# A change to a kernel

A Trainium2 kernel in raw Bass. Each change is traced through the code before it is run; then its result is given, and at the end why.

## The inputs

From the reference program:

~~~python
D_MODEL = 1024
BATCH = 1
SEQ = 512
DEPTH = 2
CHUNK = 64
Q_BLOCK = 128
NORM_EPS = 1e-6
ROPE_THETA = 500000.0
A_HEADS = 8
A_KV_HEADS = 2
A_HEAD_DIM = 64
IDX_HEADS = 4
IDX_DIM = 64
TOPK_MAX = 256
ROT_DIM = A_HEAD_DIM // 4
B_HEADS = 8
B_HEAD_DIM = 64
B_LEFT_CHUNKS = 8
B_MAX_REL = 128
C_HEADS = 4
C_HEAD_DIM = 128
C_CONV = 4
A_WIDTH = A_HEADS * A_HEAD_DIM
A_KV_WIDTH = A_KV_HEADS * A_HEAD_DIM
B_WIDTH = B_HEADS * B_HEAD_DIM
C_WIDTH = C_HEADS * C_HEAD_DIM
BRANCH_WIDTH = 512
N_BRANCH = 3
IN_SPLITS = (A_WIDTH, A_KV_WIDTH, A_KV_WIDTH, IDX_HEADS * IDX_DIM, IDX_DIM, IDX_HEADS, A_WIDTH,
             B_WIDTH, B_WIDTH, B_WIDTH, B_WIDTH,
             C_WIDTH, C_WIDTH, C_WIDTH, C_HEADS, C_HEADS, C_WIDTH, C_WIDTH,
             N_BRANCH * D_MODEL)
IN_WIDTH = sum(IN_SPLITS)
kernel_name = 'hybrid_dsa_chunkattn_mlstm_block'
_drawn_inputs = setup_inputs
def setup_inputs(seed: int = 0) -> dict:
    key = jax.random.key(seed)
    ks = jax.random.split(key, 13)
    f32 = jnp.float32
    x = jax.random.normal(ks[0], (BATCH, SEQ, D_MODEL), f32)
    norm_g = 1.0 + 0.01 * jax.random.normal(ks[1], (DEPTH, D_MODEL), f32)
    w_in = jax.random.normal(ks[2], (DEPTH, D_MODEL, IN_WIDTH), f32) * D_MODEL ** -0.5
    b_in = 0.01 * jax.random.normal(ks[3], (DEPTH, IN_WIDTH), f32)
    f_bias = jax.random.uniform(ks[4], (DEPTH, C_HEADS), f32, 3.0, 6.0)
    conv_w = jax.random.normal(ks[5], (DEPTH, C_CONV, 2 * C_WIDTH), f32) * C_CONV ** -0.5
    conv_b = 0.01 * jax.random.normal(ks[6], (DEPTH, 2 * C_WIDTH), f32)
    rel_bias = 0.1 * jax.random.normal(ks[7], (DEPTH, B_HEADS, 2 * B_MAX_REL + 1), f32)
    c_norm_w = 1.0 + 0.01 * jax.random.normal(ks[8], (DEPTH, C_WIDTH), f32)
    w_branch = jax.random.normal(ks[9], (DEPTH, N_BRANCH, BRANCH_WIDTH, D_MODEL), f32) * BRANCH_WIDTH ** -0.5
    w_out = jax.random.normal(ks[10], (DEPTH, D_MODEL, D_MODEL), f32) * D_MODEL ** -0.5
    final_g = 1.0 + 0.01 * jax.random.normal(ks[11], (D_MODEL,), f32)
    return {'x': x, 'norm_g': norm_g, 'w_in': w_in, 'b_in': b_in, 'f_bias': f_bias, 'conv_w': conv_w,
            'conv_b': conv_b, 'rel_bias': rel_bias, 'c_norm_w': c_norm_w, 'w_branch': w_branch,
            'w_out': w_out, 'final_g': final_g}
def setup_inputs(seed=0):
    import zlib
    import numpy as np
    out = dict(_drawn_inputs(seed))
    spreads = {}
    factors = {'norm_g': 4.762, 'conv_b': 8.0, 'rel_bias': 8.0, 'c_norm_w': 8.0, 'final_g': 5.656}
    for name, (base, spread) in spreads.items():
        noise = np.random.default_rng([zlib.crc32(name.encode()), seed]).standard_normal(out[name].shape)
        drawn = base * np.exp(spread * noise) if base else spread * noise
        out[name] = __import__('jax').numpy.asarray(drawn.astype(out[name].dtype))
    for name, factor in factors.items():
        out[name] = (out[name] * factor).astype(out[name].dtype)
    return out
~~~

## The kernel

This version passes the check below. Parts that the changes do not touch are left out, as marked.

~~~python
from contextlib import ExitStack
import concourse.bass as bass
from concourse import mybir
F32 = mybir.dt.float32
F32R = mybir.dt.float32r
BF16 = mybir.dt.bfloat16
ALU = mybir.AluOpType
ACT = mybir.ActivationFunctionType
P = 128
DEPTH, SEQ, D = 2, 512, 1024
NT = SEQ // P
DC = D // P
HEADS, HD = 8, 64
IDX_HEADS = 4
PROBS = 4
TOPK = 128
CH = 4
BR = 4
EPS = 1e-6
NEG = -1.0e30
INADMISSIBLE = -1.0e38
TAKEN = -3.0e38
U_IQ, U_IK, U_SMALL, U_AK, U_AV, U_AQ = 0, 2, 3, 4, 5, 6
U_BQ, U_BK, U_BV, U_CQ, U_CK, U_CV, U_AZ, U_BZ, U_CO, U_CZ = 10, 14, 18, 22, 26, 30, 34, 38, 42, 46
PROJ = 50
MIX = DC * 6
UNITS = PROJ + MIX + DC
U_OUT = PROJ + MIX
PASSES = 3 * DC
XG_UNITS = 3
FREE = 1
SLOTS = 2
RAW = 4
RAW_USES = [(UNITS - s + RAW - 1) // RAW for s in range(RAW)]
C_GATE, C_NORM, C_CONVB, C_CONVW, C_CNORM, C_FBIAS, PCOLS = PROJ, 74, 82, 90, 122, 126, 128
K_ID, K_CHUNK, K_CAUSAL, K_COS, K_SIN, KCOLS, K_SEL = 0, 128, 256, 384, 896, 1408, 1408
INDEX_AT = {12: 2, 14: 3}
CUT = ("cut", None)
ROUNDS = {8: 4, 9: 4, 10: 4, 11: 4, 12: 2, 13: 2, 14: 2, 15: 2, 16: 2}
STACK_AT = {}
for n, step in ((2, ("aq_hi", 1)), (4, ("aq_lo", 1)), (9, ("aq_hi", 2)), (11, ("aq_lo", 2)), (17, ("aq_hi", 3)), (19, ("aq_lo", 3)),
                (25, ("bq_hi", 0)), (26, ("bk_hi", 0)), (27, ("bq_lo", 0)), (28, ("bk_lo", 0))):
    STACK_AT[n] = [step]
for h in range(1, HEADS):
    for n, kind in ((28, "bq_hi"), (29, "bk_hi"), (29, "bq_lo"), (30, "bk_lo")):
        STACK_AT.setdefault(n + 4 * h, []).append((kind, h))
def schedule():
    seq = []
    flying = []
    def push(n):
        seq.append(CUT)
        if n is not None:
            seq.append(("scores", n))
        flying.append(n)
        mlstm = any(m is not None and m >= 64 for m in flying[-5:])
        for back, kind in ((1, "exp"), (2, "turn_p"), (3, "values")) if mlstm else ((2, "exp"), (4, "turn_p"), (5, "values")):
            if len(flying) >= back and flying[-back] is not None:
                seq.append((kind, flying[-back]))
    def flush():
        for _ in range(4):
            push(None)
        flying.clear()
    def units(a, b):
        seq.extend(("unit", u) for u in range(a, b))
    def index(t):
        for h in range(IDX_HEADS):
            seq.extend((CUT, ("index", (t, h))))
    def topk(t, a=0, b=TOPK // 8):
        seq.append(("topk", (t, a, b)))
# ... lines 70 to 176 left out
    for step in steps:
# ... lines 178 to 193 left out
            groups = [[]]
        else:
            groups[-1].append(step)
    return seq + [step for g in groups for step in g]
SEQUENCE = schedule()
def order(*kinds):
    steps = [s for s in SEQUENCE if s[0] in kinds]
    return {s: n for n, s in enumerate(steps)}, len(steps)
SCORE_USE, SCORE_USES = order("index", "scores")
SPARE_USE, SPARE_USES = order("turn_iw", "turn_v", "z_a", "z_b", "z_c", "turn_c", "out_gate")
SPARE_USES += 2
ITEMS = 80
GROUPS = 24
ROPE, ROPES = order("rope")
STACK_HI, STACKS = order("iq_hi", "ik_hi", "ak_hi", "aq_hi", "bq_hi", "bk_hi")
STACK_LO, _ = order("iq_lo", "ik_lo", "ak_lo", "aq_lo", "bq_lo", "bk_lo")
DVE_STEPS = 259
def item(n):
    if n < 32:
        return "a", n % HEADS, n // HEADS
    if n < 64:
        return "b", (n - 32) // NT, n % NT
    return "c", (n - 64) // NT, n % NT
def group(n):
    return (n // 4, n % 4, 4) if n < 64 else (n // 2 - 16, n % 2, 2)
def evacs(l, n):
    return l * (PROJ - 1) + (n + 1 if n < U_SMALL else n)
def build(nc, x_in, w_full, w_mix, params_in, rel_in, gains_in, consts_in, out, x_kept):
    ctx = ExitStack()
    with ctx:
        cursor = [(nc.sbuf_base + 63) // 64 * 64]
        def at(name, shape, dt, offset):
            return nc.alloc_sbuf_tensor_at(name, shape, dt, offset=offset)
        def region(size):
            a = cursor[0]
            cursor[0] += (size + 31) // 32 * 32
            assert cursor[0] <= nc.sbuf_usable_end, cursor[0]
            return a
        def sb(name, shape, dt=F32):
            size = mybir.dt.size(dt)
            for s in shape[1:]:
                size *= s
            return at(name, shape, dt, region(size))
        ROW = SEQ * 4
# ... lines 238 to 250 left out
        w_raw = sb("w_raw", [P, RAW, DC, P])
        w_hi = sb("w_hi", [P, SLOTS, DC, P], F32R)
        w_lo = sb("w_lo", [P, SLOTS, DC, P], F32R)
# ... lines 254 to 281 left out
        MASK_AT = {1: 0, 2: 256, 3: 640}
# ... lines 283 to 286 left out
        SUM_AT = [0, 512, 896, 1152]
# ... lines 288 to 300 left out
        prob_t = sb("prob_t", [P, 2, SEQ])
# ... lines 302 to 326 left out
        def psum(name):
            return ctx.enter_context(nc.psum_tensor(name, [P, SEQ], F32))
# ... lines 329 to 331 left out
        ps_o = psum("ps_o")
        spare = psum("spare")
        def sem(name):
            return ctx.enter_context(nc.semaphore(name))
# ... lines 336 to 339 left out
        w_hi_done, split_full, acc_full = sem("w_hi_done"), sem("split_full"), sem("acc_full")
# ... lines 341 to 345 left out
        spare_full, spare_free = sem("spare_full"), sem("spare_free")
# ... lines 347 to 349 left out
        score_full, score_free = sem("score_full"), [sem("score_free0"), sem("score_free1")]
        max_ready, prob_ready = sem("max_ready"), sem("prob_ready")
        turn_full, turn_free = sem("turn_full"), [sem("turn_free0"), sem("turn_free1")]
        out_full, out_free = sem("out_full"), sem("out_free")
# ... lines 354 to 356 left out
        og_used, var_ready, dev_ready, normed = sem("og_used"), sem("var_ready"), sem("dev_ready"), sem("normed")
# ... lines 358 to 362 left out
        chain, chain_mix, chain_out = sem("chain"), sem("chain_mix"), sem("chain_out")
        x_kept_s, x_back_s = sem("x_kept"), sem("x_back")
        stack_hi, stack_ready = sem("stack_hi"), sem("stack_ready")
        held = {"pe": sem("pe_held"), "dve": sem("dve_held"), "pool": sem("pool_held")}
        def hold(eng, name):
            eng.sem_inc(held[name], 1)
        block = ctx.enter_context(nc.Block())
        @block.sync
        def _(sp):
            sp.dma_start(ident, consts_in[:, K_ID:K_ID + P]).then_inc(consts_in_s[0], 16)
            for c in range(0, DC, 2):
                sp.dma_start(stage[:, :, c * P:(c + 2) * P], x_in[:, c * P:(c + 2) * P].rearrange("(t p) d -> p t d", p=P))\
                    .then_inc(x_in_s[c // 2], 16)
                if c == 0:
                    sp.dma_start(gains[:], gains_in).then_inc(consts_in_s[2], 16)
            def load(l, u, slot, source, nk, back=RAW):
                sp.wait_ge(split_full, l * UNITS + u + (RAW + 1 - back))
                sp.dma_start(w_raw[:, slot, 0:nk, :], source).then_inc(raw_full[slot], 16)
            def full(n):
                return w_full[bass.ds(n, 1), :, :].rearrange("a p (k c) -> (a p) k c", c=P)
            for l in range(DEPTH):
                sp.wait_ge(par_done, l * 3 + FREE)
                sp.dma_start(par_next[:], params_in[bass.ds(l, 1), :, :].rearrange("a p c -> (a p) c")).then_inc(params_in_s, 16)
                for u in range(2):
                    load(l, u, u, full(l * 82 + u), DC, back=2)
                for u in range(2, PROJ):
# ... lines 389 to 392 left out
                    if u == 46:
                        sp.wait_ge(score_full, l * SCORE_USES + SCORE_USE[("scores", 63)] + 1)
                        sp.dma_start(xT[:, :, :].rearrange("p c n -> p (c n)"), x_kept).then_inc(x_back_s, 16)
                with sp.Fori(0, DC // 2) as i:
# ... lines 397 to 412 left out
        def _(pool):
            pool.memset(ones[:], 1.0).then_inc(ones_ready, 1)
            pool.memset(pad[:], 0.0).then_inc(ones_ready, 1)
            pool.memset(decay_r[:].bitcast(F32), 0.0).then_inc(ones_ready, 1)
            pool.sem_inc(split_full, RAW)
            for free in (*acc_free, spare_free, *score_free, *turn_free, out_free, mix_f, mix_ready, par_done):
                pool.sem_inc(free, FREE)
            def split(l, u, slot, raw, nk):
                pool.wait_ge(w_hi_done, l * UNITS + u + 1)
                pool.tensor_tensor(w_lo[:, slot, 0:nk, :], w_raw[:, raw, 0:nk, :], w_hi[:, slot, 0:nk, :].bitcast(F32),
                                   ALU.subtract).then_inc(split_full, 1)
            for l in range(DEPTH):
                for u in range(3):
                    split(l, u, u % SLOTS, u, DC)
                for c in range(1, DC, 2):
                    pool.wait_ge(h_hi_ready, l * DC + c + 1)
                    pool.tensor_tensor(h_lo[:, c, :], pad[:, 1, 3:3 + SEQ], h_hi[:, c, :].bitcast(F32), ALU.subtract).then_inc(h_odd, 1)
                with pool.Fori(0, (PROJ - 3) // RAW) as i:
                    for b in range(3, RAW + 3):
                        split(l, i * RAW + b, b % SLOTS, b % RAW, DC)
# ... lines 433 to 441 left out
        def _(pe):
# ... lines 443 to 454 left out
            pe.transpose(spare[:, 0:P], ident, ident).then_inc(acc_full, SLOTS)
            def product(l, u, slot, uses, hi, lo, nk, first=0, to=PASSES, per_chunk=None):
                if first == 0:
                    pe.wait_ge(w_hi_done, l * UNITS + u + 1)
                    pe.wait_ge(acc_free[slot], l * (UNITS // 2) + uses + FREE)
                for i in range(first, min(to, 3 * nk)):
                    if i == 2 * nk:
                        pe.wait_ge(split_full, l * UNITS + u + (RAW + 1))
                    k = i // 2 if i < 2 * nk else i - 2 * nk
                    if per_chunk and i < 2 * nk and i % 2 == 0:
# ... lines 465 to 469 left out
            def use_spare(l, step):
                pe.wait_ge(spare_free, l * SPARE_USES + SPARE_USE[step] + 2 + FREE)
            def norm_sum(n):
                pe.wait_ge(spare_free, n * SPARE_USES + FREE)
                pe.wait_ge(sq_ready, n + 1)
                for t in range(NT):
                    last = pe.matmul(spare[:, t:t + 1], norm[:, t * P:(t + 1) * P], ones[:, 0:1], start=True, stop=True)
                last.then_inc(spare_full, 1)
            def norm_spread(n):
                pe.wait_ge(spread_ready, n + 1)
                pe.matmul(spare[:, :], ones[:, 0:P], turn[:, :], start=True, stop=True).then_inc(spare_full, 1)
            def scores_bank(l, step):
                use = SCORE_USE[step]
                pe.wait_ge(score_free[use % 2], l * (SCORE_USES // 2) + use // 2 + FREE)
                return ps_s[use % 2]
            for l in range(DEPTH):
                for kind, n in SEQUENCE:
                    step = (kind, n)
                    if kind == "passes":
                        n, first, to = n
                        product(l, n, n % 2, n // 2, h_hi if n >= XG_UNITS else xg_hi, h_lo if n >= XG_UNITS else xg_lo, DC, first, to,
                                (lambda k: pe.wait_ge(xg_ready, l * DC + k + 1)) if n == 0 else
                                (lambda k: pe.wait_ge((h_even, h_odd)[k % 2], l * (DC // 2) + k // 2 + 1)) if n == XG_UNITS else None)
# ... lines 493 to 518 left out
                    elif kind == "scores":
# ... lines 520 to 534 left out
                        else:
# ... lines 536 to 540 left out
                            pe.matmul(bank[:, t * P:w], ident_b[:, :], causal_b[:, :], start=False, stop=True).then_inc(score_full, 1)
                            pe.wait_ge(turn_free[n % 2], l * (ITEMS // 2) + n // 2 + FREE)
                            pe.wait_ge(conv_done, l * 2 * CH + 2 * CH)
                            for s in range(t + 1):
                                last = pe.matmul(ps_t[n % 2][:, s * P:(s + 1) * P], ck[:, h, s * P:(s + 1) * P],
                                                 cq[:, h, t * P:w], start=True, stop=True)
                            last.then_inc(turn_full, 1)
                    elif kind == "turn_p":
                        branch, h, t = item(n)
                        if branch != "c":
                            pe.wait_ge(turn_free[n % 2], l * (ITEMS // 2) + n // 2 + FREE)
                            pe.wait_ge(prob_ready, l * ITEMS + n + 1)
                            for s in range(t + 1):
                                last = pe.transpose(ps_t[n % 2][:, s * P:(s + 1) * P], prob[:, n % PROBS, s * P:(s + 1) * P], ident)
                            last.then_inc(turn_full, 1)
                    elif kind == "values":
                        branch, h, t = item(n)
                        pe.wait_ge(turn_free[n % 2], l * (ITEMS // 2) + n // 2 + 1 + FREE)
                        g, place, size = group(n)
                        if place == 0:
                            pe.wait_ge(out_free, l * GROUPS + g + FREE)
                        if branch != "c":
                            pe.wait_ge(spare_free, l * SPARE_USES + SPARE_USE[("turn_v", U_AV if branch == "a" else U_CQ - 1)] + 3 + FREE)
                            v, f = (av, h // BR * HD) if branch == "a" else (bv, h * HD)
                            for s in range(t + 1):
                                last = pe.matmul(ps_o[:, place * HD:(place + 1) * HD], prob_t[:, n % 2, s * P:(s + 1) * P],
                                                 v[:, s, f:f + HD], start=(s == 0), stop=(s == t))
                        else:
                            pe.wait_ge(spare_free, l * SPARE_USES + SPARE_USE[("turn_v", U_AZ - 1)] + 3 + FREE)
                            pe.wait_ge(ones_col, l + 1)
                            for s in range(t + 1):
                                last = pe.matmul(ps_o[:, place * 2 * P:place * 2 * P + P + 1], prob_t[:, n % 2, s * P:(s + 1) * P],
                                                 cv[:, s, h, :], start=(s == 0), stop=(s == t))
                        last.then_inc(out_full, 1)
                    elif kind in ("z_a", "z_b", "z_c"):
                        use_spare(l, step)
                        if kind == "z_c":
                            pe.wait_ge(normed, l + 1)
                        else:
                            pe.wait_ge(out_free, l * GROUPS + (8 if kind == "z_a" else 16) + FREE)
                        for t in range(NT):
                            last = pe.transpose(spare[:, t * P:(t + 1) * P], att[kind[2]][:, t, n * P:(n + 1) * P], ident)
                        last.then_inc(spare_full, 1)
                    elif kind == "turn_c":
                        use_spare(l, step)
                        pe.wait_ge(floor_ready, l + 1)
                        hold(pe, "pe")
# ... lines 588 to 604 left out
                product(l, U_OUT, 0, U_OUT // 2, merged_hi, merged_lo, DC, per_chunk=
                        lambda k: pe.wait_ge(mix_ready, l * DC + (k + 1 + FREE)))
                product(l, U_OUT + 1, 1, U_OUT // 2, merged_hi, merged_lo, DC)
                with pe.Fori(1, DC // 2) as i:
# ... lines 609 to 621 left out
        def _(act):
# ... lines 623 to 635 left out
            act.activation(sel_r[:, :], sel_f[:, :], ACT.Copy).then_inc(const_ready, 1)
            def high_part(l, first, uses, b, nk=DC):
                raw, slot = b % RAW, b % SLOTS
                act.wait_ge(raw_full[raw], (l * RAW_USES[raw] + uses + (b // RAW + 1)) * 16)
                act.wait_ge(acc_full, l * UNITS + first + (b + 1))
                act.activation(w_hi[:, slot, 0:nk, :], w_raw[:, raw, 0:nk, :], ACT.Copy).then_inc(w_hi_done, 1)
            for l in range(DEPTH):
                high_part(l, 0, 0, 0)
# ... lines 644 to 647 left out
                def z_tile(zn, which):
                    return ((z_tanh[:, :], z[:, :]) if zn < 8 or zn % 2 == 0 else (prob[:, 0, :], prob[:, 1, :]))[which]
                def read_sums(n):
# ... lines 651 to 653 left out
                    if U_AZ <= n < U_CO or n >= U_CZ:
# ... lines 655 to 660 left out
                        act.activation(z_tile(zn, 0), src, ACT.Tanh, bias=half, scale=0.5)
                        act.activation(z_tile(zn, 1), src, ACT.Identity, bias=bias).then_inc(z_ready, 1)
                        act.wait_ge(z_ready, l * 12 + zn + 1)
                        act.sem_inc(free, 1)
                        act.sem_inc(evac, 1)
                        return
                    if U_CO <= n < U_CZ:
                        act.wait_ge(gated_ready, l * 12 + 8)
                        if n >= U_CO + 2:
                            act.wait_ge(og_used, l * CH + n - U_CO - 1)
                        act.activation((z_tanh, z)[n % 2][:, :], src, ACT.Tanh, bias=half, scale=0.5).then_inc(evac, 1)
                        act.wait_ge(evac, evacs(l, n))
                        act.sem_inc(free, 1)
                        return
                    scale = 1.0
                    if n < XG_UNITS:
                        act.activation(iq[:, n, :] if n < U_IK else ik[:, :], src, ACT.Copy).then_inc(evac, 1)
                        act.wait_ge(evac, evacs(l, n))
                        act.sem_inc(free, 1)
# ... lines 680 to 688 left out
                    else:
# ... lines 690 to 695 left out
                        elif n - 2 >= U_BV:
                            act.wait_ge(spare_full, l * SPARE_USES + SPARE_USE[("turn_v", n - 2)] + 3)
                    act.activation(dst, src, ACT.Identity, bias=bias, scale=scale).then_inc(evac, 1)
                    act.wait_ge(evac, evacs(l, n))
                    act.sem_inc(free, 1)
                for kind, n in SEQUENCE:
# ... lines 702 to 706 left out
                    elif kind == "norm_sum":
# ... lines 708 to 712 left out
                        act.activation(par_eighth[:, :], par_next[:, :], ACT.Copy, scale=HD ** -0.5).then_inc(par_done, 1)
                        act.wait_ge(par_done, l * 3 + 3 + FREE)
                    elif kind == "h":
                        act.wait_ge(hf_ready, l * DC + n + 1)
                        act.activation(h_hi[:, n, :], pad[:, n % 2, 3:3 + SEQ], ACT.Copy).then_inc(h_hi_ready, 1)
                    elif kind == "turn_v":
# ... lines 719 to 721 left out
                        else:
                            dst = bv[:, :, (n - U_BV) * P:(n - U_BV + 1) * P] if n < U_CQ else cv[:, :, n - U_CV, 0:P]
                        act.activation(dst, spare[:, :].rearrange("p (t c) -> p t c", t=NT), ACT.Copy).then_inc(spare_free, 1)
                    elif kind == "iq_hi":
                        if n == 0:
# ... lines 727 to 777 left out
                    elif kind == "exp":
# ... lines 779 to 784 left out
                        else:
# ... lines 786 to 796 left out
                            last.then_inc(prob_ready, 1)
                            act.wait_ge(prob_ready, l * ITEMS + n + 1)
                            act.sem_inc(score_free[use % 2], 1)
                    elif kind == "turn_p":
                        branch, h, t = item(n)
                        if branch != "c":
                            act.wait_ge(turn_full, l * ITEMS + n + 1)
                            if n >= 2:
                                act.wait_ge(out_full, l * ITEMS + n - 1)
                            act.activation(prob_t[:, n % 2, 0:(t + 1) * P], ps_t[n % 2][:, 0:(t + 1) * P], ACT.Copy)\
                               .then_inc(turn_free[n % 2], 1)
# ... lines 808 to 823 left out
                with act.Fori(0, DC // 2) as i:
                    for j in range(2):
                        for b in range(3):
                            act.wait_ge(acc_full, l * UNITS + i * 12 + (PROJ + 6 * j + b + SLOTS + 1))
                            if b == 0:
                                act.wait_ge(mix_f, l * DC + i * 2 + (j + FREE))
                            act.activation(prob[:, b, :], acc[b % 2][:, :], ACT.Tanh,
                                           bias=par_half[:, bass.ds(i * 2 + (C_GATE + DC * b + j), 1)], scale=0.5).then_inc(gate_ready, 1)
# ... lines 832 to 835 left out
                        high_part(l, i * 12, i * 3, PROJ + 6 * j + 6)
                        act.wait_ge(mix_f, l * DC + i * 2 + (j + 1 + FREE))
                        act.activation(merged_hi[:, bass.ds(i * 2 + j, 1), :], gated[:, :].rearrange("p (a n) -> p a n", a=1), ACT.Copy,
                                       scale=0.5).then_inc(mix_hi, 1)
# ... lines 840 to 860 left out
        def _(dve):
            count = [0]
            def link(ins):
                count[0] += 1
                ins.then_inc(chain, 1)
                dve.wait_ge(chain, base[0] + count[0])
# ... lines 867 to 869 left out
            for c in range(DC):
                dve.wait_ge(x_step, c + 1)
                if c < DC - 1:
                    dve.wait_ge(xg_hi_done, c + 1)
                    dve.scalar_tensor_tensor(xg_lo[:, c, :], xT[:, c, :], gains[:, c:c + 1], xg_hi[:, c, :].bitcast(F32),
                                             ALU.mult, ALU.subtract).then_inc(xg_ready, 1)
                if c == 0:
                    link(dve.tensor_tensor(norm[:, :], xT[:, c, :], xT[:, c, :], ALU.mult))
# ... lines 878 to 881 left out
            PRE = count[0]
            count[0] = 0
            def norm_mean(n):
                dve.wait_ge(spare_full, n * SPARE_USES + 1)
                dve.tensor_scalar(tok[:, :], spare[:, 0:NT], 1.0 / D, EPS, ALU.mult, ALU.add).then_inc(mean_ready, 1)
            def norm_factor(n):
                dve.wait_ge(std_ready, n + 1)
                dve.reciprocal(tok[:, :], tok[:, :]).then_inc(tok_ready, 1)
                dve.wait_ge(tok_ready, n + 1)
            def norms(n):
                norm_mean(n)
                norm_factor(n)
                dve.tensor_tensor(turn[:, :].rearrange("p (t q) -> p t q", t=NT), ident.unsqueeze(1).broadcast_to([P, NT, P]),
                                  tok[:, :].unsqueeze(2).broadcast_to([P, NT, P]), ALU.mult).then_inc(spread_ready, 1)
                dve.sem_inc(spare_free, 1)
                dve.wait_ge(spare_full, n * SPARE_USES + 2)
            for l in range(DEPTH):
                base[0] = l * DVE_STEPS + PRE
                count[0] = 0
                def h_lo_part(c):
                    dve.wait_ge(h_hi_ready, l * DC + c + 1)
                    dve.tensor_tensor(h_lo[:, c, :], pad[:, 0, 3:3 + SEQ], h_hi[:, c, :].bitcast(F32), ALU.subtract).then_inc(h_even, 1)
                dve.wait_ge(xg_hi_done, l * DC + DC)
                dve.scalar_tensor_tensor(xg_lo[:, DC - 1, :], xT[:, DC - 1, :], gains[:, bass.ds(l * DC + (DC - 1), 1)],
                                         xg_hi[:, DC - 1, :].bitcast(F32), ALU.mult, ALU.subtract).then_inc(xg_ready, 1)
                for kind, n in SEQUENCE:
                    step = (kind, n)
                    if kind == "norm_sum":
                        norms(l)
                        dve.wait_ge(par_done, l * 3 + 1 + FREE)
                    elif kind == "h":
                        if n >= 2:
# ... lines 914 to 918 left out
                    elif kind == "unit" and n == U_SMALL:
                        dve.wait_ge(acc_full, l * UNITS + n + (SLOTS + 1))
                        src = acc[n % 2]
                        dve.wait_ge(par_done, l * 3 + 3 + FREE)
                        dve.tensor_scalar(i_row[:, :], src[32:32 + CH, :], par[32:32 + CH, n:n + 1], None, ALU.add)
                        dve.tensor_scalar(f_row[:, :], src[64:64 + CH, :], par[64:64 + CH, n:n + 1],
# ... lines 925 to 933 left out
                    elif kind == "rope":
                        dve.wait_ge(evac, evacs(l, n))
                        t = (iq[:, n, :] if n < U_IK else ik[:, :] if n == U_IK else ak[:, :] if n == U_AK else aq[:, n - U_AQ, :])
                        if n < XG_UNITS:
                            link(dve.tensor_tensor(t, t, spare[:, :], ALU.mult))
                            link(dve.tensor_scalar(t, t, par[:, n:n + 1], None, ALU.add))
                            if n == XG_UNITS - 1:
                                dve.wait_ge(hf_ready, l * DC + DC)
                                dve.sem_inc(spare_free, 1)
                        swap = [i + 8 if i < 8 else i - 8 if i < 16 else i for i in range(32)]
                        hold(dve, "dve")
                        link(dve.stream_shuffle(turn[:, :], t, swap))
                        link(dve.tensor_tensor(turn[:, :], turn[:, :], sin, ALU.mult))
                        link(dve.tensor_tensor(t, t, cos, ALU.mult))
                        dve.tensor_tensor(t, t, turn[:, :], ALU.add).then_inc(roped, 1)
                        dve.wait_ge(roped, l * ROPES + ROPE[step] + 1)
                    elif kind == "index":
                        t, h = n
                        use = SCORE_USE[step]
                        w = (t + 1) * P
                        dve.wait_ge(score_free[use % 2], l * (SCORE_USES // 2) + use // 2 + 1 + FREE)
                        dst = score[:, t % 2, 0:w]
                        if h == 0:
                            dve.tensor_scalar(dst, prob[:, h % 2, 0:w], iw[:, t, h:h + 1], None, ALU.mult).then_inc(score_part, 1)
                        else:
                            dve.scalar_tensor_tensor(dst, prob[:, h % 2, 0:w], iw[:, t, h:h + 1], dst, ALU.mult, ALU.add)\
                               .then_inc(score_part, 1)
                        dve.wait_ge(score_part, l * 12 + (t - 1) * 4 + h + 1)
                        if h == IDX_HEADS - 1:
                            link(dve.memset(score[0:P // 2, t % 2, w - P // 2:w], INADMISSIBLE))
# ... lines 964 to 970 left out
                    elif kind == "ik_lo":
                        dve.wait_ge(stack_hi, l * STACKS + STACK_HI[("ik_hi", n)] + 1)
                        dve.tensor_tensor(ik_s[:, 1, :], ik[:, :], ik_s[:, 0, :].bitcast(F32), ALU.subtract).then_inc(stack_ready, 1)
                    elif kind == "ak_lo":
                        dve.wait_ge(stack_hi, l * STACKS + STACK_HI[("ak_hi", n)] + 1)
# ... lines 976 to 988 left out
                    elif kind == "bq_lo":
                        dve.wait_ge(stack_hi, l * STACKS + STACK_HI[("bq_hi", n)] + 1)
                        p, q = (0, HD) if n % 2 == 0 else (HD, 0)
                        dve.tensor_tensor(bq_s[n % 2][q:q + HD, :], bq[p:p + HD, n // 2, :], bq_s[n % 2][p:p + HD, :].bitcast(F32),
                                          ALU.subtract).then_inc(stack_ready, 1)
                    elif kind == "bk_lo":
                        dve.wait_ge(stack_hi, l * STACKS + STACK_HI[("bk_hi", n)] + 1)
                        p = n % 2 * HD
                        for o in (0, HD):
                            last = dve.tensor_tensor(bk_s[n % 2][1][o:o + HD, :], bk[p:p + HD, n // 2, :],
                                                     bk_s[n % 2][0][p:p + HD, :].bitcast(F32), ALU.subtract)
                        last.then_inc(stack_ready, 1)
                    elif kind == "topk":
                        t, a, b = n
                        s = score[:, t % 2, 0:(t + 1) * P]
                        for _ in range(a, b):
                            hold(dve, "dve")
                            link(dve.max(top8[:, :], s))
                            hold(dve, "dve")
                            link(dve.match_replace(s, top8[:, :], s, TAKEN))
                        if b == TOPK // 8:
                            link(dve.tensor_scalar(key_mask[:, MASK_AT[t]:MASK_AT[t] + (t + 1) * P], s,
                                                   0.5 * (TAKEN + INADMISSIBLE), NEG, ALU.is_gt, ALU.mult))
                    elif kind == "conv":
                        n, part = n
                        dve.wait_ge(evac, evacs(l, U_CQ + n))
                        x = pad[:, n % 2, :]
                        for tap in ((3, 2), (1, 0))[part]:
# ... lines 1017 to 1023 left out
                    elif kind == "conv_gate":
                        dve.wait_ge(conv_tanh, l * 8 + n + 1)
                        dst = cq[:, n, :] if n < CH else ck[:, n - CH, :]
                        dve.scalar_tensor_tensor(dst, z_tanh[:, :], 1.0, turn[:, :], ALU.add, ALU.mult).then_inc(conv_done, 1)
                        dve.wait_ge(conv_done, l * 8 + n + 1)
                    elif kind == "scores":
                        branch, h, t = item(n)
                        use = SCORE_USE[step]
                        w = (t + 1) * P
                        if branch != "c":
                            dve.wait_ge(score_full, l * SCORE_USES + use + 1)
                            if n >= PROBS:
                                dve.wait_ge(turn_full, l * ITEMS + n - PROBS + 1)
                            if branch == "b":
                                if t == 0:
                                    dve.wait_ge(rel_in_s[h % 2], l * 64 + 16 * (h // 2 + 1))
                                mask = rel[:, h % 2, SEQ - w:SEQ]
                            else:
                                mask = key_mask[:, MASK_AT[t]:MASK_AT[t] + w] if t else consts[:, K_CHUNK:K_CHUNK + P]
                            hold(dve, "dve")
                            dve.tensor_tensor_reduce(out=prob[:, n % PROBS, 0:w], in0=ps_s[use % 2][:, 0:w], in1=mask, scale=-1.0,
                                                     scalar=3.0e38, op0=ALU.add, op1=ALU.min,
                                                     accum_out=neg_max[:, n % 4:n % 4 + 1]).then_inc(max_ready, 1)
                            dve.wait_ge(max_ready, l * 64 + n + 1)
                            dve.sem_inc(score_free[use % 2], 1)
                    elif kind == "turn_p":
                        branch, h, t = item(n)
                        if branch == "c":
                            dve.wait_ge(turn_full, l * ITEMS + n + 1)
                            dve.wait_ge(prob_ready, l * ITEMS + n + 1)
                            dve.wait_ge(out_full, l * ITEMS + n - 1)
                            w = (t + 1) * P
                            dve.scalar_tensor_tensor(prob_t[:, n % 2, 0:w], ps_t[n % 2][:, 0:w], 0.25 * P ** -0.5, prob[:, n % PROBS, 0:w],
                                                     ALU.mult, ALU.mult).then_inc(turn_free[n % 2], 1)
                    elif kind == "values":
                        branch, h, t = item(n)
                        dve.wait_ge(out_full, l * ITEMS + n + 1)
                        g, place, size = group(n)
                        if place < size - 1:
                            continue
                        dve.wait_ge(out_free, l * GROUPS + g + FREE)
                        if branch != "c":
                            o = n % 8 - 3
                            link(dve.reciprocal(row_inv[:, :], row_sum[:, o:o + 4]))
                            dst = (att["a"][:, t, (h - 3) * HD:(h + 1) * HD].rearrange("p (g d) -> p g d", g=4) if branch == "a"
                                   else att["b"][:, :, h * HD:(h + 1) * HD])
                            dve.tensor_tensor(dst, ps_o[:, 0:4 * HD].rearrange("p (g d) -> p g d", g=4),
                                              row_inv[:, :].unsqueeze(2).broadcast_to([P, 4, HD]), ALU.mult).then_inc(out_free, 1)
                        else:
                            pair = ps_o[:, :].rearrange("p (g c) -> p g c", g=2)
                            inv = row_inv[:, 0:2].unsqueeze(2)
                            link(dve.scalar_tensor_tensor(inv, pair[:, :, P:P + 1], -1.0, floor_t[:, t - 1:t + 1, h:h + 1],
                                                          ALU.mult, ALU.max))
                            link(dve.tensor_tensor(inv, inv, pair[:, :, P:P + 1], ALU.max))
                            link(dve.reciprocal(inv, inv))
                            dve.tensor_tensor(att["c"][:, t - 1:t + 1, h * P:(h + 1) * P], pair[:, :, 0:P],
                                              inv.broadcast_to([P, 2, P]), ALU.mult).then_inc(out_free, 1)
                    elif kind in ("z_a", "z_b", "z_c"):
                        zn = "abc".index(kind[2]) * BR + n
# ... lines 1083 to 1090 left out
                    elif kind == "y_split":
                        dve.wait_ge(y_hi_ready, l * 12 + n + 1)
                        dve.tensor_tensor((ya_lo, yb_lo, yc_lo)[n // BR][:, n % BR, :], gated[:, :],
                                          (ya_hi, yb_hi, yc_hi)[n // BR][:, n % BR, :].bitcast(F32), ALU.subtract).then_inc(y_ready, 1)
                        dve.wait_ge(y_ready, l * 12 + n + 1)
                    elif step == ("rows", 0):
# ... lines 1097 to 1121 left out
                    elif kind == "out_gate":
                        dve.wait_ge(spare_full, l * SPARE_USES + SPARE_USE[step] + 3)
                        y = att["c"][:, :, n * P:(n + 1) * P]
                        dve.scalar_tensor_tensor(y, spare[:, :].rearrange("p (t q) -> p t q", t=NT), 1.0, y, ALU.add, ALU.mult)\
                           .then_inc(og_used, 1)
                        dve.wait_ge(og_used, l * CH + n + 1)
                        dve.sem_inc(spare_free, 1)
                        for t in range(NT):
                            link(dve.bn_stats(stats[:, t, :], y[:, t, :]))
                            hold(dve, "dve")
                            link(dve.bn_aggr(moments[:, t, n, :], stats[:, t, :]))
                    elif kind == "deviation":
                        dve.tensor_scalar(dev[:, :, :], moments[:, :, :, 1], 4.0 * EPS, None, ALU.add).then_inc(var_ready, 1)
                        dve.wait_ge(dev_ready, l + 1)
                        link(dve.reciprocal(dev[:, :, :], dev[:, :, :]))
                        for t in range(NT):
                            for h in range(CH):
                                y = att["c"][:, t, h * P:(h + 1) * P]
                                last = dve.tensor_scalar(y, y, moments[:, t, h, 0:1], dev[:, t, h:h + 1], ALU.subtract, ALU.mult)
                        last.then_inc(normed, 1)
                assert count[0] == DVE_STEPS, count[0]
                hold(dve, "dve")
                with dve.Fori(0, DC) as j:
                    for b in range(3):
                        dve.wait_ge(acc_full, l * UNITS + j * 6 + (PROJ + 3 + b + SLOTS + 1))
                        dve.wait_ge(gate_ready, l * 24 + j * 3 + (b + 1))
                        if b == 0:
                            dve.wait_ge(mix_ready, l * DC + j + FREE)
                        dve.scalar_tensor_tensor((gated, z, z)[b][:, :], prob[:, b, :], 1.0, acc[(3 + b) % 2][:, :], ALU.add, ALU.mult)\
                           .then_inc(chain_mix, 1)
# ... lines 1152 to 1158 left out
                    dve.scalar_tensor_tensor(merged_lo[:, bass.ds(j, 1), :], gated[:, :].rearrange("p (a n) -> p a n", a=1), 0.5,
                                             merged_hi[:, bass.ds(j, 1), :].bitcast(F32), ALU.mult, ALU.subtract).then_inc(mix_ready, 1)
                dve.memset(norm[:, :], 0.0).then_inc(chain_out, 1)
                dve.wait_ge(chain_out, l * (2 * DC + 1) + 1)
                hold(dve, "dve")
                dve.wait_ge(x_back_s, 16 * (l + 1))
                def x_update(c, chunk, slot):
                    xc, part = xT[:, chunk, :], "p (a n) -> p a n"
                    dve.wait_ge(acc_full, l * UNITS + c + (U_OUT + SLOTS + 1))
                    dve.tensor_tensor(xc, xc, acc[slot][:, :].rearrange(part, a=1), ALU.add).then_inc(x_step, 1)
                    dve.wait_ge(x_step, l * DC + c + (DC + 1))
                    dve.sem_inc(acc_free[slot], 1)
                    dve.tensor_tensor(turn[:, :].rearrange(part, a=1), xc, xc, ALU.mult).then_inc(chain_out, 1)
                    dve.wait_ge(chain_out, l * (2 * DC + 1) + c * 2 + 2)
                    dve.tensor_tensor(norm[:, :], norm[:, :], turn[:, :], ALU.add).then_inc(chain_out, 1)
                    dve.wait_ge(chain_out, l * (2 * DC + 1) + c * 2 + 3)
                def xg_low(c, chunk, gain):
                    dve.wait_ge(xg_hi_done, l * DC + c + (DC + 1))
                    dve.scalar_tensor_tensor(xg_lo[:, chunk, :], xT[:, chunk, :], gain, xg_hi[:, chunk, :].bitcast(F32),
                                             ALU.mult, ALU.subtract).then_inc(xg_ready, 1)
                with dve.Fori(0, DC // 2 - 1) as i:
                    for b in range(2):
# ... lines 1181 to 1195 left out
def kernel(**inputs):
# ... lines 1197 to 1203 left out
    def cols(start):
        return np.arange(start, start + P)
# ... lines 1206 to 1215 left out
    def take(m, c):
        padded = np.concatenate([m, np.zeros(m.shape[:-1] + (1,), f32)], axis=-1)
        return padded[..., c]
    def unit(m, c):
        t = take(m, c)
        return t.reshape(DEPTH, -1, P, P).transpose(0, 2, 1, 3).reshape(DEPTH, P, -1)
# ... lines 1222 to 1225 left out
    def chunks(m):
        return m.reshape(DEPTH, -1, P).transpose(0, 2, 1)
# ... lines 1228 to 1253 left out
    args = [nc.dram_tensor(k, v.shape, mybir.dt.from_np(v.dtype), kind="ExternalInput").ap() for k, v in arrays.items()]
    out = nc.dram_tensor("out", (SEQ, D), F32, kind="ExternalOutput").ap()
    x_kept = nc.dram_tensor("x_kept", (P, DC * SEQ), F32, kind="Internal").ap()
# ... lines 1257 to 1260 left out
~~~

## The check

Each version is built for the chip and then run in the instruction-level simulator with its race detector on. The run must end, and the outputs must be finite and agree with the reference within bounds. A version can fail by a data race, a semaphore race, a deadlock, NaN or inf, wrong values, a read of memory that it has not written, or a refusal by the build. The simulator fills memory that was never written with NaN and refuses most reads of bytes that still belong to an earlier tile.

## Change 1, to the kernel above

~~~diff
--- before.py
+++ after.py
@@ -31,6 +31,7 @@
 FREE = 1
 SLOTS = 2
 RAW = 4
+PIECE = 2
 RAW_USES = [(UNITS - s + RAW - 1) // RAW for s in range(RAW)]
 C_GATE, C_NORM, C_CONVB, C_CONVW, C_CNORM, C_FBIAS, PCOLS = PROJ, 74, 82, 90, 122, 126, 128
 K_ID, K_CHUNK, K_CAUSAL, K_COS, K_SIN, KCOLS, K_SEL = 0, 128, 256, 384, 896, 1408, 1408
@@ -419,8 +420,11 @@
                 pool.sem_inc(free, FREE)
             def split(l, u, slot, raw, nk):
                 pool.wait_ge(w_hi_done, l * UNITS + u + 1)
-                pool.tensor_tensor(w_lo[:, slot, 0:nk, :], w_raw[:, raw, 0:nk, :], w_hi[:, slot, 0:nk, :].bitcast(F32),
-                                   ALU.subtract).then_inc(split_full, 1)
+                for k in range(0, nk, PIECE):
+                    part = slice(k, k + PIECE)
+                    last = pool.tensor_tensor(w_lo[:, slot, part, :], w_raw[:, raw, part, :], w_hi[:, slot, part, :].bitcast(F32),
+                                              ALU.subtract)
+                last.then_inc(split_full, 1)
             for l in range(DEPTH):
                 for u in range(3):
                     split(l, u, u % SLOTS, u, DC)
@@ -558,12 +562,13 @@
                         pe.wait_ge(turn_free[n % 2], l * (ITEMS // 2) + n // 2 + 1 + FREE)
                         g, place, size = group(n)
                         if place == 0:
-                            pe.wait_ge(out_free, l * GROUPS + g + FREE)
+                            pe.wait_ge(out_free, l * GROUPS + (g if branch == "c" else max(g - 1, 0)) + FREE)
                         if branch != "c":
                             pe.wait_ge(spare_free, l * SPARE_USES + SPARE_USE[("turn_v", U_AV if branch == "a" else U_CQ - 1)] + 3 + FREE)
                             v, f = (av, h // BR * HD) if branch == "a" else (bv, h * HD)
                             for s in range(t + 1):
-                                last = pe.matmul(ps_o[:, place * HD:(place + 1) * HD], prob_t[:, n % 2, s * P:(s + 1) * P],
+                                o = g % 2 * 4 * HD + place * HD
+                                last = pe.matmul(ps_o[:, o:o + HD], prob_t[:, n % 2, s * P:(s + 1) * P],
                                                  v[:, s, f:f + HD], start=(s == 0), stop=(s == t))
                         else:
                             pe.wait_ge(spare_free, l * SPARE_USES + SPARE_USE[("turn_v", U_AZ - 1)] + 3 + FREE)
@@ -575,7 +580,7 @@
                     elif kind in ("z_a", "z_b", "z_c"):
                         use_spare(l, step)
                         if kind == "z_c":
-                            pe.wait_ge(normed, l + 1)
+                            pe.wait_ge(normed, l * CH + n + 1)
                         else:
                             pe.wait_ge(out_free, l * GROUPS + (8 if kind == "z_a" else 16) + FREE)
                         for t in range(NT):
@@ -1067,7 +1072,8 @@
                             link(dve.reciprocal(row_inv[:, :], row_sum[:, o:o + 4]))
                             dst = (att["a"][:, t, (h - 3) * HD:(h + 1) * HD].rearrange("p (g d) -> p g d", g=4) if branch == "a"
                                    else att["b"][:, :, h * HD:(h + 1) * HD])
-                            dve.tensor_tensor(dst, ps_o[:, 0:4 * HD].rearrange("p (g d) -> p g d", g=4),
+                            src = ps_o[:, g % 2 * 4 * HD:(g % 2 + 1) * 4 * HD]
+                            dve.tensor_tensor(dst, src.rearrange("p (g d) -> p g d", g=4),
                                               row_inv[:, :].unsqueeze(2).broadcast_to([P, 4, HD]), ALU.mult).then_inc(out_free, 1)
                         else:
                             pair = ps_o[:, :].rearrange("p (g c) -> p g c", g=2)
@@ -1134,11 +1140,11 @@
                         dve.tensor_scalar(dev[:, :, :], moments[:, :, :, 1], 4.0 * EPS, None, ALU.add).then_inc(var_ready, 1)
                         dve.wait_ge(dev_ready, l + 1)
                         link(dve.reciprocal(dev[:, :, :], dev[:, :, :]))
-                        for t in range(NT):
-                            for h in range(CH):
+                        for h in range(CH):
+                            for t in range(NT):
                                 y = att["c"][:, t, h * P:(h + 1) * P]
                                 last = dve.tensor_scalar(y, y, moments[:, t, h, 0:1], dev[:, t, h:h + 1], ALU.subtract, ALU.mult)
-                        last.then_inc(normed, 1)
+                            last.then_inc(normed, 1)
                 assert count[0] == DVE_STEPS, count[0]
                 hold(dve, "dve")
                 with dve.Fori(0, DC) as j:
~~~

### Trace

**1. Hunks in order.**
- Constant `PIECE = 2`, used only in `split`.
- Pool `split`: one subtract over `nk` chunks becomes subtracts of two chunks each. It touches `w_lo`, `w_raw`, `w_hi` and `split_full`.
- PE `values`: for branches a and b the `out_free` threshold falls by one group. The output columns become `g % 2 * 256 + place * 64` of `ps_o`.
- PE `z_c`: the wait on `normed` becomes `l * CH + n + 1`.
- DVE `values`: reads half `g % 2` of `ps_o` for a and b.
- DVE `deviation`: loops swapped to h outer, with `normed` raised once per head.

**2. Pool split.** With `nk = 8` the slices are 0:2, 2:4, 4:6, 6:8. If a mix unit passes 4 chunks they are 0:2, 2:4. Do they cover everything? Yes, for any even `nk`; the calls for mix units are left out, and `BR = 4` with `MIX = DC * 6` suggests 4.

Is one increment on the last piece enough? The Trainium skill's GPSIMD page says that cores are not synchronised between consecutive Pool instructions, but each core starts instruction N+1 only after finishing its own share of N. An instruction completes when all eight cores have drained their writes. The last piece therefore signals only after every core has passed the earlier pieces. No piece reads what another piece wrote, so that page's stale-read warning does not apply. The subtract stays a legal SBUF operation, still gives one `split_full` per unit, and keeps the wait `w_hi_done >= l * UNITS + u + 1` in front of all pieces. This hunk is sound.

**3. `normed`.** DVE now raises it after h = 0, 1, 2, 3: values 1..4 in layer 0 and 5..8 in layer 1. PE `z_c` n = 0 waits for 1, n = 3 for 4; in layer 1, n = 0 waits for 5.

Does `z_c` n read only head n? `att[kind[2]][:, t, n * P:(n + 1) * P]` over t is exactly head n, whose four `tensor_scalar` writes precede the increment in the strict-FIFO DVE queue. Later heads write other columns. `dev` and `moments` are complete before the loop, through `link` and the earlier steps. No other wait on `normed` is printed; if one sits in the left-out lines, it is not judged here. Closed by the printed thresholds.

**4. Addresses in `ps_o`.** `psum("ps_o")` is `[P, SEQ]` in F32: 512 × 4 = 2048 bytes per partition, one whole bank.
- Group 0 (n = 0..3): columns 0, 64, 128, 192; DVE reads 0:256.
- Group 1 (n = 4..7): columns 256, 320, 384, 448; DVE reads 256:512.
- Group 15 (n = 60..63): upper half, reads 256:512.

Writer and reader name the same half, and the largest end is 512. Shapes match `p (g d)` with g = 4. Addresses are right.

**5. Bytes reused across groups.** Group 0 waits `max(-1, 0) + 1 = 1`, Pool's initial raise. Group 1 also waits for 1. Group 2 waits for 2, so group 0 is evacuated before its half is overwritten. Group 15 waits for 15, so groups 0..13 are out. In layer 1 group 0 waits for 25: all 24 groups of layer 0 are read. Group 16 (branch c) keeps the full threshold 17, so the pair layout finds both halves free. No byte is overwritten before its read.

Can `out_free` be met by different increments? Pool raises it once, and DVE waits for `l * GROUPS + g + FREE` before each of its own increments, so the values come in one order. Closed.

**6. Accumulation bits.** Does `start=(s == 0)` of group 1 spoil group 0? It clears the written bits of the bank but not the data. All of group 0's matmuls, each accumulation closed at `s == t`, precede it on PE, and the matmuls complete in program order. Group 0's finished values remain for DVE. Closed.

**7. Who orders PE's group 1 against DVE's read of group 0?** The removed strictness was the only printed guard that made PE wait for DVE's `then_inc(out_free, 1)` of the previous group. Take layer 0, n = 3 and n = 4.
- PE `values` 3 writes columns 192:256 and raises `out_full` to 4.
- DVE `values` 3 waits for `out_full >= 4`, takes the linked reciprocal, then reads `ps_o[:, 0:256]` on all 128 partitions and raises `out_free` to 2.
- PE `values` 4 waits for `turn_free[0] >= 4 // 2 + 1 + 1 = 4`, for `out_free >= 1` (already true), and for an old `spare_free`. Then it writes `ps_o[:, 256:320]` on all 128 partitions.

The two touch different bytes of the same bank, in all four quadrants.

**8. Is there an indirect order?** `turn_free[0]` at 4 comes from ScalarE's copy for item 4, which waits for `turn_full >= 5` and `out_full >= 3`. These are PE increments.

By `push`, outside the mLSTM part, push m issues scores m, exp m−1, turn_p m−3, values m−4. PE's `values` 4 is in push 8 and DVE's `values` 3 in push 7. In push 8 PE's `scores` 8 needs a `score_free` on the bank used two uses earlier, and that release on DVE is `scores` 6, which comes before `values` 3. `turn_p` 5 needs `prob_ready` 6, which rests on DVE's `scores` 5, also earlier. None of these passes through the DVE read.

`interleave` and parts of `schedule` and `product` are left out, and steps placed between pushes might add an order for some group, as a `stack_ready` wait could. The same pattern arises at all fifteen transitions g = 1..15 of each layer, and the printed waits give no order at the first.

**9. Does a shared bank matter when bytes differ?** The Trainium skill's PSUM page says that a TensorE write with a VectorE read of one bank × quadrant raises a collision, disjoint columns included, and that guarding must be by bank × quadrant, not by address. The hardware does not arbitrate, and the colliding reader mostly gets wrong data. Splitting one bank into halves is therefore no double buffer. The finding stands: an unordered write and read on `ps_o`.

**10. Weighing.** The pool pieces and the per-head `normed` are sound, nothing grows in SBUF, no cycle of waits is added because each new threshold is lower or is reached earlier, and no unwritten bytes are read. What remains is the relaxed `out_free` wait with both halves in one bank, first met between groups 0 and 1 of layer 0. The expected failure is a race report for a PSUM bank conflict. The residual chance of a pass lies in unseen schedule steps, or in a detector that compares bytes only.

Verdict before the run: it fails with a data race (chance of passing: 10 in 100).

### Result

The version failed with a data race.

~~~text
PsumBankConflict: PSUM bank conflict (core 0): DVE READ(ps_o) and the earlier PE WRITE(ps_o) both use PSUM bank 6, partitions 0-31, and nothing orders them: the earlier instruction is PE instruction #591 and engine DVE is only synchronized with PE instructions through #581.
Prior Instruction I-1882 :  PE Matmult wait:S[spare_free]>=5 out=[dt.float32@ps_o_set+256:[[512, 128], [1, 64]]] in=[dt.float32@av_68_set+64:[[512, 128], [1, 64]], dt.float32@prob_t_106_set:[[1024, 128], [1, 128]]] start_tensor_calc=True stop_tensor_calc=True tile_size=(128, 128) tile_position=(0, 0)  update:S[out_full]++1
Current Instruction I-10296 : DVE TensorTensor wait:S[chain]>=118 out=[dt.float32@att_a_86_set:[[2048, 128], [1, 256]]] in=[dt.float32@ps_o_set:[[512, 128], [1, 256]], dt.float32@row_inv_123_set:[[4, 128], [1, 4], [0, 64]]] op=AluOpType.mult  update:S[out_free]++1
~~~

## Trying a fix

Steps 7 and 9 found it: PE #591 writes `ps_o_set+256`, group 1's half, while DVE, synchronized with PE through #581, reads `ps_o[:, 0:256]`, both bank 6. The `max(g - 1, 0)` threshold is the fault; PE must again wait for group g−1's `out_free`.

~~~diff
--- before.py
+++ after.py
@@ -563,5 +563,5 @@
                         g, place, size = group(n)
                         if place == 0:
-                            pe.wait_ge(out_free, l * GROUPS + (g if branch == "c" else max(g - 1, 0)) + FREE)
+                            pe.wait_ge(out_free, l * GROUPS + g + FREE)
                         if branch != "c":
                             pe.wait_ge(spare_free, l * SPARE_USES + SPARE_USE[("turn_v", U_AV if branch == "a" else U_CQ - 1)] + 3 + FREE)
~~~

Group 1 now waits for `out_free` at 2, raised by DVE's read of group 0, and every later transition gains the same order. The alternating halves stay and their addresses match. The threshold is the one of the passing kernel, so no new cycle of waits arises. The remaining risk is a hidden second fault: a left-out wait on `normed` that still counts once per layer, or an odd `nk` in `split`. Both seem unlikely. Chance of passing: 90 in 100.

The patched version passed the check.

The patched version passed, so PE again waits for DVE's read before the next group, in either half; it was not run on a chip. The patch cures the fault and gives up the overlap of PE's writes with that read, so the alternating halves remain without it. The Pool pieces and the per-head `normed` passed together with the rest. The forecast's doubts about `normed` and `nk` rested on left-out lines.

## Why change 1 failed

The rule that decides the case is the one of the Trainium skill's PSUM page: guard by bank × quadrant, not by address. Before the change, the threshold `l * GROUPS + g + FREE` at each group's first item kept PE behind DVE's read of the previous group. A chip would be harmed when the two overlap: that page measured an error and mostly wrong read data for a TensorE write against a VectorE read, disjoint columns included.

The trace in hindsight. Step 7 decided it, with the two items, their columns and the missing order. Step 9 supplied the bank rule.

Step 10 says "each new threshold is lower or is reached earlier". For `z_c` n = 3 in layer 0 the `normed` threshold rises from 1 to 4, and both values follow the same sixteenth `tensor_scalar`. No cycle follows from that. Step 1 says that for branches a and b the `out_free` threshold falls by one group; for group 0 it stays at `l * GROUPS + FREE`, the value that step 5 uses.

Step 8 left open whether unseen schedule steps order the pair; the message settles that they do not. Step 2 guessed 4 chunks for mix units, and step 3 left unseen `normed` waits open. The patched version keeps the Pool pieces and the per-head `normed`, and the check accepts them there. The trace named no second fault, and no run showed one.

To carry over. When a change splits one PSUM tile into halves and lets the writer run a group ahead, add up the tile's bytes: if both halves lie in one 2 KiB bank and share a quadrant, TensorE's next write still has to wait for VectorE's read of the other half.
